# A change to a kernel

A Trainium2 kernel in raw Bass. Each change is traced through the code before it is run; then its result is given, and at the end why.

## The inputs

From the reference program:

~~~python
D_MODEL = 1024
BATCH = 1
SEQ = 1024
DEPTH = 2
DEC_BATCH = 8
DEC_SEQ = 1
PAST_LEN = 256
PAGE_SIZE = 128
MLSTM_HEADS = 4
MLSTM_DV = D_MODEL // 2 // MLSTM_HEADS
MLSTM_DK = MLSTM_DV // 2
MLSTM_CHUNK = 128
FOX_HEADS = 8
FOX_DH = D_MODEL // 2 // FOX_HEADS
Q_BLOCK = 128
RWKV_DH = 64
RWKV_HEADS = D_MODEL // RWKV_DH
RWKV_DECAY_RANK = 64
RWKV_A_RANK = 64
RWKV_G_RANK = 128
FFN_HIDDEN = -(-8 * D_MODEL // (3 * 256)) * 256
EPS = 1e-6
GN_EPS = 64e-5
IN_SIZES = (MLSTM_HEADS * MLSTM_DK, MLSTM_HEADS * MLSTM_DK, MLSTM_HEADS * MLSTM_DV, MLSTM_HEADS * MLSTM_DV,
            MLSTM_HEADS, MLSTM_HEADS, FOX_HEADS * FOX_DH, FOX_HEADS * FOX_DH, FOX_HEADS * FOX_DH, FOX_HEADS)
IN_COLS = sum(IN_SIZES)
MIX_WIDTH = MLSTM_HEADS * MLSTM_DV + FOX_HEADS * FOX_DH
kernel_name = 'mlstm_fox_rwkv7_hybrid_step'
~~~

The reference program's inputs, by name, type and shape:

~~~text
x_prompt: float32 [1, 1024, 1024]
x_sample: float32 [8, 1, 1024]
cache_fox_k: float32 [1, 20, 128, 8, 64]
cache_fox_v: float32 [1, 20, 128, 8, 64]
cache_fox_lf: float32 [1, 20, 128, 8]
state_mlstm_c: float32 [1, 8, 4, 64, 128]
state_mlstm_n: float32 [1, 8, 4, 64]
state_mlstm_m: float32 [1, 8, 4]
state_rwkv_s: float32 [1, 8, 16, 64, 64]
state_rwkv_shift: float32 [1, 8, 1024]
page_table: int32 [8, 2]
norm_g: float32 [2, 4, 1024]
hyb_w_in: float32 [1, 1024, 3088]
mlstm_i_bias: float32 [1, 4]
mlstm_f_bias: float32 [1, 4]
mlstm_out_g: float32 [1, 512]
fox_f_bias: float32 [1, 8]
hyb_w_out: float32 [1, 1024, 1024]
rwkv_mix: float32 [1, 6, 1024]
rwkv_w_r: float32 [1, 1024, 1024]
rwkv_w_k: float32 [1, 1024, 1024]
rwkv_w_v: float32 [1, 1024, 1024]
rwkv_w_o: float32 [1, 1024, 1024]
rwkv_w0: float32 [1, 1024]
rwkv_w1: float32 [1, 1024, 64]
rwkv_w2: float32 [1, 64, 1024]
rwkv_a0: float32 [1, 1024]
rwkv_a1: float32 [1, 1024, 64]
rwkv_a2: float32 [1, 64, 1024]
rwkv_g1: float32 [1, 1024, 128]
rwkv_g2: float32 [1, 128, 1024]
rwkv_k_k: float32 [1, 1024]
rwkv_k_a: float32 [1, 1024]
rwkv_r_k: float32 [1, 16, 64]
rwkv_ln_w: float32 [1, 1024]
rwkv_ln_b: float32 [1, 1024]
ffn_w_gate: float32 [2, 1024, 2816]
ffn_w_up: float32 [2, 1024, 2816]
ffn_w_down: float32 [2, 2816, 1024]
~~~

## The kernel

This version passes the check below. Parts that the changes do not touch are left out, as marked.

~~~python
import math
from contextlib import ExitStack
import numpy as np
import concourse.bass as bass
from concourse import mybir
F32 = mybir.dt.float32
F32R = mybir.dt.float32r
I32 = mybir.dt.int32
ALU = mybir.AluOpType
ACT = mybir.ActivationFunctionType
AX = mybir.AxisListType
P = 128
D = 1024
TP = 1024
NS = 8
T = TP + NS
KT = D // P
# ... lines 18 to 28 left out
FH, DH = 8, 64
RH = 16
NPAGES, PAGE = 2, 128
BIG = 1.0e30
START = 1
LN2 = math.log(2.0)
class Steps:
    def __init__(self, sem, names):
        self.sem, self.names = sem, list(names)
    def __getitem__(self, name):
        return self.names.index(name) + 1
    def of(self, name, n):
        return n * len(self.names) + self[name]
    def chain(self, eng, ins, name, n=None):
        ins.then_inc(self.sem, 1)
        eng.wait_ge(self.sem, (self[name] if n is None else self.of(name, n)) + START)
class Order:
    def __init__(self, sem, names, ahead, first, end, items):
        self.sem, self.value, self.done = sem, {}, 0
# ... lines 48 to 57 left out
def decoder_step(nc, io):
    with ExitStack() as ctx:
# ... lines 60 to 65 left out
        def sb(name, shape, dt=F32):
            return nc.alloc_sbuf_tensor_at(name, shape, dt, offset=take(4 * int(np.prod(shape[1:]))))
        sems = []
        def sem(name):
            sems.append(ctx.enter_context(nc.semaphore(name)))
            return sems[-1]
# ... lines 72 to 74 left out
        def dram(name, shape):
            return nc.dram_tensor(name, shape, F32, kind="Internal").ap()
        ident = sb("ident", [P, P])
        ones = sb("ones", [P, P])
        base_xT = take(KT * T * 4)
        xT = nc.alloc_sbuf_tensor_at("xT", [P, KT, T], F32, offset=base_xT)
# ... lines 81 to 87 left out
        EPS_C, ONE_C, SHIFT_C, GN_C = (cst[:, i:i + 1] for i in range(4))
        SIZE = {"hl": 2 * KT * T * 4, "o": KT * T * 4, "h": KT * T * 4, "s": 5 * T * 4}
        base = {r: take(n) for r, n in SIZE.items()}
        small = [take(544), 544]
        def at(region, name, shape, offset, dt=F32):
# ... lines 93 to 109 left out
        ROW = T * 4
# ... lines 111 to 115 left out
        sq = at("s", "sq", [P, 2, T], 0)
# ... lines 117 to 122 left out
        PS = ctx.enter_context(nc.psum_tensor("PS", [P, 8, 512], F32))
# ... lines 124 to 185 left out
        def load_x_sync(sp):
# ... lines 187 to 191 left out
            for name, shape in (("norm_g", "l i (k p) -> (l i k) p"), ("rwkv_mix", "o i (k p) -> (o i k) p"),
# ... lines 193 to 195 left out
                src = io[name].rearrange(shape or "o (k p) -> (o k) p", **({"h": 2} if "h d" in shape else {"p": P}))
# ... lines 197 to 230 left out
        def x_copy(eng_copy, half, t):
            src = PS[:, 2 * (t % 2) + half, :].rearrange("p (k n) -> p k n", k=4)
# ... lines 233 to 353 left out
        def load_w(sp, u, k, src, dst=None):
# ... lines 355 to 384 left out
        def load_pairs(sp, name, pairs, w, c0=0, k_off=0):
# ... lines 386 to 389 left out
        def store_scalar(act, name, pairs, dst, row0, s0, func=ACT.Copy, k_off=0):
# ... lines 391 to 528 left out
        def gates_gpsimd(pool):
# ... lines 530 to 538 left out
            pool.affine_select(out=mask_st[:, :], in_=mask_st[:, :], compare_op=ALU.is_ge, fill=BIG,
                               base=0, pattern=[[1, P]], channel_multiplier=-1).then_inc(gp, 1)
            pool.affine_select(out=mask_ts[:, :], in_=mask_ts[:, :], compare_op=ALU.is_ge, fill=-BIG,
                               base=0, pattern=[[-1, P]], channel_multiplier=1).then_inc(gp, 1)
# ... lines 543 to 640 left out
        BH = NS * MH
# ... lines 642 to 649 left out
        def packer(region, start=0):
            off = [start]
            def put(name, shape, dt=F32):
                a = off[0]
                off[0] += (4 * int(np.prod(shape[1:])) + 31) // 32 * 32
                places[name] = (region, a, off[0])
                return at(region, name, shape, a, dt)
            return put
        put = packer("h", 9216)
# ... lines 659 to 664 left out
        put = packer("o", 28992)
        d_h, d_hn, d_sq = put("d_h", [BH, DV]), put("d_hn", [BH, DV]), put("d_sq", [BH, DV])
        put = packer("o", 31040)
# ... lines 668 to 673 left out
        put = packer("h", 1024)
# ... lines 675 to 737 left out
        def sample_gpsimd(pool):
# ... lines 739 to 741 left out
            EP.chain(pool, pool.affine_select(out=d_tri[:, :], in_=ones[:, :], compare_op=ALU.is_ge, fill=0.0,
                                              base=-1, pattern=[[-1, P]], channel_multiplier=1), "tri")
            for name, base, m in (("s1", 0, 1), ("s2", R4 - 1, -1)):
                EP.chain(pool, pool.affine_select(out=d_spread[:, :], in_=d_spread[:, :], compare_op=ALU.is_ge, fill=0.0,
                                                  base=base, pattern=[[m, P]], channel_multiplier=-m * R4), name)
            for name, base, m in (("g1", 0, 1), ("g2", R4 - 1, -1)):
                EP.chain(pool, pool.affine_select(out=d_gather[:, :], in_=d_gather[:, :], compare_op=ALU.is_ge, fill=0.0,
                                                  base=base, pattern=[[-m * R4, BH]], channel_multiplier=m), name)
# ... lines 750 to 786 left out
        def sample_vector(dve, x):
            c = lambda ins, name: EV.chain(dve, ins, name)
            tt, ts, stt = nc.vector.tensor_tensor, nc.vector.tensor_scalar, nc.vector.scalar_tensor_tensor
# ... lines 790 to 812 left out
                c(nc.vector.tensor_reduce(d_par[:, DV:DV + 1], d_t4[:, :], AX.X, ALU.add), "ns")
# ... lines 814 to 824 left out
                dve.wait_ge(EA.sem, EA["rs"] + START)
# ... lines 826 to 831 left out
        def hybrid_sync(sp):
            def weights(t):
# ... lines 834 to 1002 left out
        def hybrid_vector(dve):
            tt, stt = nc.vector.tensor_tensor, nc.vector.scalar_tensor_tensor
# ... lines 1005 to 1209 left out
        def fox_tensor(pe):
# ... lines 1211 to 1213 left out
            def turn_kv(p, n, h):
                ring_free(pe, f"{n}{p}.{h}")
                src = (fx_in_v if n == "v" else fx_in_k)[p % 2]
# ... lines 1217 to 1332 left out
        def fox_scalar(act):
            def keep_kv(p, n, h):
                name = f"{n}{p}.{h}"
                dst = (fx_vt if n == "v" else fx_kt)[p % 2]
# ... lines 1337 to 1402 left out
        def fox_vector(dve):
# ... lines 1404 to 1420 left out
            def sample(j):
                c = lambda ins, name: FV.chain(dve, ins, name)
                tt, ts, stt = nc.vector.tensor_tensor, nc.vector.tensor_scalar, nc.vector.scalar_tensor_tensor
# ... lines 1424 to 1501 left out
        rw = dram("rw", [6 * D, T])
        RW = {n: i * D for i, n in enumerate("rkvsag")}
        mix2 = dram("mix2", [D, T])
# ... lines 1505 to 1511 left out
        NZ = 4
# ... lines 1513 to 1515 left out
        z_out = [sem(f"z_out{i}") for i in range(NZ)]
        xkeep = dram("xkeep", [P, KT * T])
        MIXES = (("w", 1), ("a", 4), ("g", 5), ("r", 0), ("k", 2), ("v", 3))
        LORA = (("w", "wa", slice(0, 64), ACT.Tanh, "s"), ("a", "wa", slice(64, 128), ACT.Copy, "a"),
# ... lines 1520 to 1610 left out
        def mixes_tensor(pe):
            def tile(n, u, k, full, also=lambda kt: None):
                pe.wait_ge(w_split[u], k + 1 + START)
                pe.wait_ge(psum_free[u], k + START)
                for kt in range(KT):
                    pe.wait_ge(act_ready, KT * (R0 + n) + kt + 1 + START)
                    for part, (w, x) in enumerate(((w_hi, act_hi), (w_hi, act_lo), (w_lo, act_hi))):
                        for c in range(NCH):
                            mm = nc.tensor.matmul(PS[:, 3 * u + c, 0:CH], w[:, u, kt, :], x[:, kt, CH * c:CH * c + CH],
                                                  start=(kt == 0 and part == 0), stop=(kt == KT - 1 and part == 2))
                    mm.then_inc(full if kt == KT - 1 else act_used, 1)
                    also(kt)
            def second(n, j):
                rows = LORA[n][2]
# ... lines 1625 to 1664 left out
        def mixes_scalar(act):
# ... lines 1666 to 1671 left out
            def first(n):
                m, pair, rows, func, _ = LORA[n]
# ... lines 1674 to 1684 left out
            def rounded(n):
                rows = LORA[n][2]
# ... lines 1687 to 1692 left out
            def keep(n, j):
# ... lines 1694 to 1700 left out
                dst = chunks(z_st[q % NZ][:, :])
# ... lines 1702 to 1753 left out
        def mixes_vector(dve):
            h0, a0 = KT * made(R0), KT * R0
            for g in range(KT * len(MIXES) + 1):
# ... lines 1757 to 1764 left out
                if g >= 1:
# ... lines 1766 to 1771 left out
                    if 1 <= n <= 3 and k == 1:
                        rows = LORA[n - 1][2]
                        dve.wait_ge(lora_hi_ready, n + START)
                        nc.vector.tensor_tensor(lora_lo[rows, :], lora[rows, :], lora_hi[rows, :].bitcast(F32), ALU.subtract).then_inc(lora_ready, 1)
        C0 = math.exp(-0.5)
        NG = 2
        GP = RH // 2 // NG
        GH = 2 * GP
        ITEMS = NT * NG
# ... lines 1781 to 1783 left out
        arenas = {"xT": [base_xT, base_xT + KT * ROW], "regions": [base["hl"], base["s"] + 3 * ROW], "weights": [slots["w_hi"], slots["w_lo"] + 2 * KT * P * 4]}
        def room(name, shape, arena="regions"):
            offset, end = arenas[arena]
            arenas[arena][0] += (4 * int(np.prod(shape[1:])) + 31) // 32 * 32
            assert arenas[arena][0] <= end, (name, arenas[arena][0] - end)
            return nc.alloc_sbuf_tensor_at(name, shape, F32, offset=offset)
# ... lines 1790 to 1799 left out
        t_V, t_B, t_K = (room(f"t_{n}", [P, slots_, W4]) for n, slots_ in (("V", 3), ("B", 2), ("K", 2)))
        g_N, g_AK, g_RB, g_RK = (room(f"g_{n}", [P, 2, GH, P]) for n in ("N", "AK", "RB", "RK"))
        i_nc, i_C = room("i_nc", [P, GH, 32]), room("i_C", [P, 5, GH, 32])
        i_X, i_T = room("i_X", [P, 2, 2, GH, 32]), room("i_T", [P, GH, 32])
        i_XT, i_Xa, i_T64 = room("i_XT", [P, GH, P]), room("i_Xa", [P, GH, DH]), room("i_T64", [P, GH, DH])
        q_rhs, q_u = room("q_rhs", [P, 2, GP, DH]), room("q_u", [P, 2, GP, DH])
        q_S = room("q_S", [P, NG, 2, GP, DH])
        q_y, q_sq, q_rs = (room(f"q_{n}", [P, GP, P], "weights") for n in ("y", "sq", "rs"))
        q_o = room("q_o", [P, 2, GP, P], "weights")
        m_reset = room("m_reset", [P, GP, P], "xT")
        m_strict, m_incl, m_bd64, m_cen, m_bd32 = (room(f"m_{n}", [P, P], "xT") for n in ("strict", "incl", "bd64", "cen", "bd32"))
# ... lines 1811 to 1824 stand in the diff
        BA = Order(sem("sc_act"), "t:s sq:s pe0:s iP:s D:n t4:i ln:s rs:s ysq:o t8:i yln:o yrs:o t16:i tV:s nc:s n:s t32:i tB:s w21:i x21:i t64:i y:n f:s tK:s t2:s rkc:s", AHEAD, -2, ITEMS + 1, ITEMS)
        BV = Order(sem("sc_dve"), "cs:s mid:s cc:s dm:n xs2:i x2:i rhs:n ss:s xs4:i x4:i u:n kkn:s A:s xs8:i x8:i yn:o st:n S:n B:s xs16:i x16:i K:s ct:s xi:s xt:s ak:s bv:s rb:s tr:i", AHEAD, -2, ITEMS + 1, ITEMS)
        BP = Order(sem("sc_pe"), "pAS:n pT4:i pkk:s pcen:o pX4:i pU:n pT8:i pvar:o pX8:i pBU:n ptV:s pT16:i pX16:i pN:s pT32:i pY:n pX32:i pAK:s ptB:s pT64:i pbon:s pRB:s pX64:i ptK:s pT2:s pRK:s pX2:s", AHEAD, -2, ITEMS + 1, ITEMS)
# ... lines 1828 to 1834 stand in the diff
        quad = lambda i: slice(32 * i, 32 * i + 32)
        item = lambda n: (n // NG, n % NG)
# ... lines 1837 to 1839 left out
        def per_pair(name, g):
            return vecs[:, VEC[name] + GP * g:VEC[name] + GP * g + GP].rearrange("p (q o) -> p q o", o=1).broadcast_to([P, GP, P])
        def per_col(name):
# ... lines 1843 to 1848 stand in the diff
            for i in range(NZ):
                sp.wait_ge(z_out[i], 16 * 24 // NZ + START)
            for u in range(2):
                sp.wait_ge(stored[u], 16 * (S0 + 8) + START)
            for k in range(-4, ITEMS + 1):
                n, o = k + 4, k - 1
                if n < ITEMS:
                    c, g = item(n)
                    part = lambda name: tile(rw[RW[name] + W4 * g:RW[name] + W4 * g + W4, P * c:P * c + P])
# ... lines 1858 to 1864 left out
                            sp.wait_ge(stored[u], 16 * (S0 + 8 + GP // 2 * (g + 1)) + START)
                    for name in "vg":
# ... lines 1867 to 1878 stand in the diff
                    sp.dma_start(tile(mix2[W4 * g:W4 * g + W4, P * c:P * c + P]), q_o[:, o % 2, :, :]).then_inc(out_st[o % 2], 16)
            for g in range(NG):
                sp.wait_ge(SC["s_copied"], g + 1 + START)
                sp.dma_start(io["p_rwkv_s"][0, 0, GH * g:GH * g + GH].rearrange("h v k -> v h k"),
                             s_kept[g].rearrange("v (h k) -> v h k", k=DH)).then_inc(SC["s_out"], 16)
# ... lines 1884 to 1890 stand in the diff
            for m in (2, 4, 8, 16, 32, 64):
                view = d_bd[m][:, :].rearrange("p (q i) -> p q i", i=m)
                GM.chain(pool, pool.affine_select(out=view, in_=ones[:, :].rearrange("p (q i) -> p q i", i=m), compare_op=ALU.is_ge, fill=0.0,
                                                  base=0, pattern=[[-m, P // m], [0, m]], channel_multiplier=1), f"bd{m}a")
                GM.chain(pool, pool.affine_select(out=view, in_=view, compare_op=ALU.is_ge, fill=0.0,
                                                  base=m - 1, pattern=[[m, P // m], [0, m]], channel_multiplier=-1), f"bd{m}b")
            GM.chain(pool, pool.affine_select(out=m_strict[:, :], in_=ones[:, :], compare_op=ALU.is_ge, fill=0.0,
                                              base=-1, pattern=[[1, P]], channel_multiplier=-1), "strict")
        def levels_gpsimd(pool):
# ... lines 1900 to 1903 left out
            GM.chain(pool, pool.affine_select(out=m_incl[:, :], in_=ones[:, :], compare_op=ALU.is_ge, fill=0.0,
                                              base=0, pattern=[[1, P]], channel_multiplier=-1), "incl")
# ... lines 1906 to 1908 left out
        def masks_vector(dve):
            tt, ts = nc.vector.tensor_tensor, nc.vector.tensor_scalar
# ... lines 1911 to 1916 left out
        def scan_gpsimd(pool):
# ... lines 1918 to 1920 left out
            pool.sem_inc(SC["region"], 1)
            GM.chain(pool, pool.memset(q_S[:, :, 0, :, :], 0.0), "S")
            for k in range(-2, ITEMS + 1):
                s, i, o = k + 2, k + 1, k - 1
                if s < ITEMS:
# ... lines 1926 to 1929 left out
                        pool.wait_ge(BV.sem, BV.of("kkn", s - 1))
# ... lines 1931 to 1938 left out
                    tt(f_kp[:, :, :], f_in["k"][:, x, :, :], f_t[:, :, :], ALU.mult).then_inc(BG.sem, BG.turn("kp", s))
                    pool.wait_ge(BG.sem, BG.of("kp", s))
                    tt(f_rk[:, :, :], f_rk[:, :, :], f_kp[:, :, :], ALU.mult).then_inc(BG.sem, BG.turn("rk", s))
# ... lines 1942 to 1945 left out
                    tt(f_R[:, s % 3, :, :], f_in["r"][:, x, :, :], f_Pe[:, :, 1:P + 1], ALU.mult).then_inc(BG.sem, BG.turn("R", s))
                    pool.wait_ge(BV.sem, BV.of("kkn", s))
                    if s:
# ... lines 1949 to 1955 stand in the diff
                    pool.wait_ge(BV.sem, BV.of("yn", o))
                    if o >= 2:
# ... lines 1958 to 1960 left out
                    tt(q_o[:, o % 2, :, :], q_o[:, o % 2, :, :], f_e[:, o % 4, :, :], ALU.add).then_inc(BG.sem, BG.turn("o", o))
                if 0 <= i < ITEMS:
# ... lines 1963 to 1965 left out
                    spread = lambda w, blocks: i_X[:, i % 2, w, :, :].rearrange("p h (r t) -> p h r t", r=1).broadcast_to([P, GH, blocks, 32])
# ... lines 1967 to 1969 left out
                if s < ITEMS:
                    g, x = s % NG, s % 2
                    bv = f_e[:, s % 4, :, :]
                    pool.wait_ge(BV.sem, BV.of("bv", s))
                    pool.wait_ge(in_b[s % 2], 32 * (s // 2 + 1) + START)
                    tt(bv, bv, per_pair("rwkv_ln_b", g), ALU.add).then_inc(BG.sem, BG.turn("ea", s))
# ... lines 1976 to 1979 left out
        def scan_tensor(pe):
# ... lines 1981 to 2006 left out
            for k in range(-2, ITEMS + 1):
# ... lines 2008 to 2010 left out
                S = q_S[:, n % NG, (n // NG) % 2, :, :]
# ... lines 2012 to 2016 left out
                        pe.wait_ge(BV.sem, BV.of("S", n - 1))
# ... lines 2018 to 2030 left out
                    pe.wait_ge(BA.sem, BA.of("sq", s))
# ... lines 2032 to 2034 left out
                        pe.wait_ge(ZV.sem, ZV["ss"] + START)
                    if k == 3:
                        pe.wait_ge(ZV.sem, ZV["bv"] + START)
# ... lines 2038 to 2046 left out
                    pe.wait_ge(BV.sem, BV.of("tr", n))
# ... lines 2048 to 2063 left out
                        pe.wait_ge(BV.sem, BV.of("ss", s))
# ... lines 2065 to 2081 left out
                        pe.wait_ge(BV.sem, BV.of("ss", s))
# ... lines 2083 to 2141 left out
                    pe.wait_ge(BG.sem, BG.of("rk", s))
                    pe.wait_ge(BA.sem, BA.of("tB", s))
                    sums(m_bd64, f_rk, 4).then_inc(BP.sem, BP.turn("pbon", s))
                    pe.wait_ge(BG.sem, BG.of("R", s))
# ... lines 2146 to 2154 left out
                    pe.wait_ge(BV.sem, BV.of("bv", s))
# ... lines 2156 to 2162 left out
                        pe.wait_ge(BV.sem, BV.of("tr", i))
# ... lines 2164 to 2167 left out
                        pe.wait_ge(ZA.sem, ZA["sq"] + START)
                        mm(PS[:, 4, 0:8 * NS], m_bd64[:, :], z_ns[:, :, :].rearrange("p k t -> p (k t)"), start=True, stop=True).then_inc(ZT.sem, 1)
                    else:
                        pe.wait_ge(ZV.sem, ZV["rk"] + START)
                        mm(PS[:, 4, 0:8 * NS], m_bd64[:, :], z_rk[:, :, :].rearrange("p k t -> p (k t)"), start=True, stop=True).then_inc(ZT.sem, 1)
            pe.wait_ge(BV.sem, BV.of("S", ITEMS - 1))
# ... lines 2174 to 2177 left out
        def scan_scalar(act):
            AC = nc.scalar.activation
            nc.scalar.preload_act_table_set("natural_log_exp_and_others")
            act.wait_ge(SC["region"], 1 + START)
            for k in range(-2, ITEMS + 1):
# ... lines 2183 to 2189 left out
                if live_s:
# ... lines 2191 to 2193 left out
                        act.wait_ge(BG.sem, BG.of("kp", s - 1))
# ... lines 2195 to 2198 left out
                    if s:
                        act.wait_ge(BV.sem, BV.of("kkn", s - 1))
                    AC(f_ns[:, :, :], f_kk[:, :, :], ACT.Square).then_inc(BA.sem, BA.turn("sq", s))
                    act.wait_ge(BV.sem, BV.of("cc", s))
                    if s:
                        act.wait_ge(BV.sem, BV.of("A", s - 1))
                        act.wait_ge(BG.sem, BG.of("R", s - 1))
                        act.wait_ge(BV.sem, BV.of("K", s - 1))
                    AC(f_Pe[:, :, 1:P + 1], f_cs[:, :, :], ACT.Exp, scale=-C0)
                    AC(f_Pe[:, :, 0:1], c_mid[:, s % 4, :].rearrange("p (q o) -> p q o", o=1), ACT.Exp, scale=C0).then_inc(BA.sem, BA.turn("pe0", s))
                    AC(f_iP[:, :, :], f_cs[:, :, :], ACT.Exp, scale=C0).then_inc(BA.sem, BA.turn("iP", s))
# ... lines 2210 to 2215 stand in the diff
                if k == 1:
                    act.wait_ge(ZV.sem, ZV["ss"] + START)
                    AC(z_ns[:, :, :], z_ns[:, :, :], ACT.Ln, scale=2.0 ** 20).then_inc(ZA.sem, 1)
                    act.wait_ge(ZA.sem, ZA["ln"] + START)
                    AC(z_ns[:, :, :], z_ns[:, :, :], ACT.Exp, scale=-0.5, bias=SHIFT_C).then_inc(ZA.sem, 1)
                if live_i:
                    keep_T(4)
                if live_s:
                    act.wait_ge(BV.sem, BV.of("ss", s))
                    AC(f_ns[:, :, :], f_ns[:, :, :], ACT.Ln, scale=2.0 ** 20).then_inc(BA.sem, BA.turn("ln", s))
                    act.wait_ge(BA.sem, BA.of("ln", s))
                    AC(f_ns[:, :, :], f_ns[:, :, :], ACT.Exp, scale=-0.5, bias=SHIFT_C).then_inc(BA.sem, BA.turn("rs", s))
# ... lines 2228 to 2269 left out
                if live_s:
# ... lines 2271 to 2273 left out
                    for q in range(GP):
                        ins = AC(f_f[:, s % 4, q, :], f_in["g"][:, x, q, :], ACT.Identity, scale=vec("rwkv_ln_w", GP * g + q))
# ... lines 2276 to 2278 left out
                    keep_T(2)
                    act.wait_ge(BP.sem, BP.of("pRK", s))
                    nc.scalar.copy(g_RK[:, x, :, :], two_banks(0)).then_inc(BA.sem, BA.turn("rkc", s))
# ... lines 2282 to 2287 stand in the diff
            dve.wait_ge(SC["region"], 1 + START)
            for k in range(-2, ITEMS + 1):
                s, i, n, o = k + 2, k + 1, k, k - 1
                live_s, live_i, live_n, live_o = s < ITEMS, 0 <= i < ITEMS, 0 <= n < ITEMS, 0 <= o
                g, x = s % NG, s % 2
                def add_X(m):
                    dve.wait_ge(BP.sem, BP.of(f"pX{m}", i))
                    X, XT = (wide(i_X[:, i % 2, w, :, :]) for w in range(2))
                    tt(X, PS[:, 3, 0:32 * GH], X, ALU.add).then_inc(BV.sem, BV.turn(f"xs{m}", i))
                    dve.wait_ge(BV.sem, BV.of(f"xs{m}", i))
                    nc.vector.transpose(XT, X).then_inc(BV.sem, BV.turn(f"x{m}", i))
                if live_s:
# ... lines 2300 to 2302 left out
                    nc.vector.tensor_tensor_scan(wide(f_cs[:, :, :]), wide(m_reset[:, :, :]), wide(f_in["s"][:, x, :, :]), 0.0, ALU.mult, ALU.add).then_inc(BV.sem, BV.turn("cs", s))
                    dve.wait_ge(BV.sem, BV.of("cs", s))
                    ts(column(c_mid[:, s % 4, :]), f_cs[:, :, P - 1:P], 0.5, None, ALU.mult).then_inc(BV.sem, BV.turn("mid", s))
                    dve.wait_ge(BV.sem, BV.of("mid", s))
                    tt(f_cs[:, :, :], f_cs[:, :, :], column(c_mid[:, s % 4, :]).broadcast_to([P, GP, P]), ALU.subtract).then_inc(BV.sem, BV.turn("cc", s))
                if live_n:
                    if n:
                        dve.wait_ge(BA.sem, BA.of("D", n - 1))
                    if live_s:
                        tt(c_dm[:, :], c_mid[:, n % 4, :], c_mid[:, s % 4, :], ALU.add).then_inc(BV.sem, BV.turn("dm", n))
# ... lines 2313 to 2319 stand in the diff
                    dve.wait_ge(ZT.sem, ZT["ss"] + START)
                    ts(z_ns[:, :, :], PS[:, 4, 0:8 * NS].rearrange("p (k t) -> p k t", t=NS), 1e-24, None, ALU.max).then_inc(ZV.sem, 1)
                if k == 2:
                    dve.wait_ge(ZA.sem, ZA["rs"] + START)
                    ZV.chain(dve, tt(z_kk[:, :, :], z_kk[:, :, :], z_ns[:, :, :], ALU.mult), "kkn")
                    tt(z_b[:, :, :], z_kk[:, :, :], z_in["a"][:, :, :], ALU.mult).then_inc(ZV.sem, 1)
                    dve.wait_ge(ZP.sem, ZP["rk"] + START)
                    tt(z_rk[:, :, :], z_rk[:, :, :], z_kp[:, :, :], ALU.mult).then_inc(ZV.sem, 1)
# ... lines 2328 to 2338 stand in the diff
                if live_i:
                    add_X(4)
                if live_n:
                    dve.wait_ge(BP.sem, BP.of("pU", n))
                    nc.vector.tensor_copy(q_u[:, :, :, :].rearrange("p e q v -> p (e q v)"), PS[:, 6, :]).then_inc(BV.sem, BV.turn("u", n))
                if live_s:
                    dve.wait_ge(BA.sem, BA.of("rs", s))
                    tt(f_kk[:, :, :], f_kk[:, :, :], f_ns[:, :, :], ALU.mult).then_inc(BV.sem, BV.turn("kkn", s))
# ... lines 2347 to 2352 stand in the diff
                    dve.wait_ge(BA.sem, BA.of("yrs", o))
                    tt(q_y[:, :, :], bank(5), q_rs[:, :, :], ALU.mult).then_inc(BV.sem, BV.turn("yn", o))
                if live_n:
# ... lines 2356 to 2358 left out
                    tt(new, PS[:, 7, 0:DH * GP].rearrange("p (q v) -> p q v", v=DH), q_S[:, gn, cn % 2, :, :], ALU.add).then_inc(BV.sem, BV.turn("st", n))
                    dve.wait_ge(BV.sem, BV.of("st", n))
                    dve.wait_ge(BA.sem, BA.of("D", n))
                    tt(new, new, column(c_D[:, n % 2, :]).broadcast_to([P, GP, DH]), ALU.mult).then_inc(BV.sem, BV.turn("S", n))
                if live_s:
                    dve.wait_ge(BG.sem, BG.of("b", s))
                    dve.wait_ge(BA.sem, BA.of("iP", s))
# ... lines 2366 to 2371 stand in the diff
                        dve.wait_ge(BP.sem, BP.of("pRK", s - 1))
                    tt(f_K[:, :, :], f_kp[:, :, :], f_iP[:, :, :], ALU.mult).then_inc(BV.sem, BV.turn("K", s))
                    dve.wait_ge(BA.sem, BA.of("nc", s))
                    tt(i_C[:, :, :, :], i_nc[:, :, :].rearrange("p (o h) t -> p o h t", o=1).broadcast_to([P, 5, GH, 32]),
                       m_lev[:, :, :].rearrange("p l (o t) -> p l o t", o=1).broadcast_to([P, 5, GH, 32]), ALU.mult).then_inc(BV.sem, BV.turn("ct", s))
                    dve.wait_ge(BV.sem, BV.of("ct", s))
                    tt(i_X[:, x, 1, :, :], i_C[:, 0, :, :], every(m_ic, GH), ALU.add).then_inc(BV.sem, BV.turn("xi", s))
                    dve.wait_ge(BV.sem, BV.of("xi", s))
# ... lines 2380 to 2385 left out
                    tt(f_e[:, s % 4, :, :], bank(4), f_in["v"][:, x, :, :], ALU.mult).then_inc(BV.sem, BV.turn("bv", s))
                    dve.wait_ge(BP.sem, BP.of("pRB", s))
                    tt(g_RB[:, x, :, :], two_banks(0), every(m_incl, GH), ALU.mult).then_inc(BV.sem, BV.turn("rb", s))
# ... lines 2389 to 2480 stand in the diff
        y_stored = sem("y_stored")
        def y_tensor(pe):
            pe.wait_ge(x_ready, 4 * KT + START)
            for t in range(NT + 1):
                for half in range(2):
# ... lines 2486 to 2488 left out
                    for k in range(4):
                        mm = nc.tensor.transpose(PS[0:n, half, P * k:P * k + P], xT[:, 4 * half + k, P * t:P * t + n], ident[:, :])
# ... lines 2491 to 2511 left out
        def _(sp):
# ... lines 2513 to 2522 left out
            out_weights(sp, "out0", w_out, range(1, 4))
            ffn_sync(sp, 0)
            shift_sync(sp)
# ... lines 2526 to 2532 stand in the diff
            ffn_sync(sp, 1)
            y_sync(sp)
        @block.gpsimd
# ... lines 2536 to 2549 left out
        def _(pe):
# ... lines 2551 to 2558 left out
            ffn_tensor(pe, 0, 2)
            stats_tensor(pe, 3)
            stats_tensor(pe, 4)
# ... lines 2562 to 2568 stand in the diff
            ffn_tensor(pe, 1, 10)
            stats_tensor(pe, 7)
            y_tensor(pe)
        @block.scalar
        def _(act):
# ... lines 2574 to 2581 left out
            stats_scalar(act, 2, xT, lambda eng, k: eng.wait_ge(x_ready, 0 * KT + k + 1 + START))
            split_scalar(act, 2)
            ffn_scalar(act, 0, 3)
            stats_scalar(act, 4, xT, lambda eng, k: eng.wait_ge(x_ready, 1 * KT + k + 1 + START))
# ... lines 2586 to 2592 stand in the diff
            split_scalar(act, 10)
            ffn_scalar(act, 1, 7)
            y_copy(act, 0, nc.scalar.copy)
        @block.vector
        def _(dve):
# ... lines 2598 to 2608 left out
            ffn_vector(dve, 0, 2, 3)
            add_normed_vector(dve, 3, 1)
# ... lines 2611 to 2617 stand in the diff
            split_vector(dve, 10, normed(dve, 6))
            ffn_vector(dve, 1, 10, 7)
            add_normed_vector(dve, 7, 3)
            y_copy(dve, 1, nc.vector.tensor_copy)
_INS = ['x_prompt', 'x_sample', 'cache_fox_k', 'cache_fox_v', 'cache_fox_lf', 'state_mlstm_c', 'state_mlstm_n',
    'state_mlstm_m', 'state_rwkv_s', 'state_rwkv_shift', 'page_table', 'norm_g', 'hyb_w_in', 'mlstm_i_bias',
    'mlstm_f_bias', 'mlstm_out_g', 'fox_f_bias', 'hyb_w_out', 'rwkv_mix', 'rwkv_w_r', 'rwkv_w_k', 'rwkv_w_v',
    'rwkv_w_o', 'rwkv_w0', 'rwkv_w1', 'rwkv_w2', 'rwkv_a0', 'rwkv_a1', 'rwkv_a2', 'rwkv_g1', 'rwkv_g2',
    'rwkv_k_k', 'rwkv_k_a', 'rwkv_r_k', 'rwkv_ln_w', 'rwkv_ln_b', 'ffn_w_gate', 'ffn_w_up', 'ffn_w_down']
# ... lines 2627 to 2632 left out
def kernel(**inputs):
# ... lines 2634 to 2638 left out
    arrays, io = {}, {}
    for name in _INS:
        a = _np.ascontiguousarray(inputs[name])
        arrays[f"in_{name}_dram"] = a
        io[name] = nc.dram_tensor(f"in_{name}_dram", a.shape, _mybir.dt.from_np(a.dtype), kind="ExternalInput").ap()
    for i, (name, shape) in enumerate(_OUTS):
        io[name] = nc.dram_tensor(f"out_{i}_dram", shape, _mybir.dt.float32, kind="ExternalOutput").ap()
# ... lines 2646 to 2648 left out
~~~

## The check

Each version is built for the chip and then run in the instruction-level simulator with its race detector on. The run must end, and the outputs must be finite and agree with the reference within bounds. A version can fail by a data race, a semaphore race, a deadlock, NaN or inf, wrong values, a read of memory that it has not written, or a refusal by the build. The simulator fills memory that was never written with NaN and refuses most reads of bytes that still belong to an earlier tile.

## Change 1, to the kernel above

~~~diff
--- before.py
+++ after.py
@@ -1811,14 +1811,29 @@
         m_lev, m_ic = room("m_lev", [P, 5, 32], "xT"), room("m_ic", [P, 32], "xT")
         c_mid, c_dm, c_D = room("c_mid", [P, 4, GP]), room("c_dm", [P, GP]), room("c_D", [P, 2, GP])
         c_oka = room("c_oka", [P, 8], "xT")
-        z_in = {n: room(f"z_{n}", [P, 8, NS]) for n in "rkav"}
-        z_kk, z_ns, z_b, z_kp, z_rk, z_bv = (room(f"z_{n}", [P, 8, NS]) for n in "kk ns b kp rk bv".split())
+        z_in = {n: room(f"z_{n}", [P, 8, NS]) for n in "ka"}
+        z_ns, z_rk = room("z_ns", [P, 8, NS]), room("z_rk", [P, 8, NS])
+        EN = "srvgpkbewl"
+        z_all = room("z_all", [P, len(EN), 8, NS], "xT")
+        z_in.update({n: z_all[:, EN.index(n), :, :] for n in "srvg"})
+        z_kp, z_kk, z_b, z_bv, z_lnw, z_lnb = (z_all[:, EN.index(n), :, :] for n in "pkbewl")
+        HD, VP = RH * NS, 4
+        VR = DH // VP
+        e_t = room("e_t", [HD, VR, DH], "weights")
+        e_S = room("e_S", [HD, DH, DH])
+        arenas["regions"][1] = base["s"] + SIZE["s"]
+        e_tr, e_all = room("e_tr", [P, len(EN), 2, 32]), room("e_all", [HD, len(EN), DH])
+        e_sa, e_y, e_sq, e_yt = (room(n, [HD, DH], "weights") for n in ("e_sa", "e_y", "e_sq", "e_yt"))
+        e_mu, e_var, e_ln, e_rs = (room(n, [HD, 1], "weights") for n in ("e_mu", "e_var", "e_ln", "e_rs"))
+        R = {n: e_all[:, i, :] for i, n in enumerate(EN)}
+        e_S_in, e_rows_in, e_out = sem("e_S_in"), sem("e_rows_in"), sem("e_out")
+        QA = Steps(sem("e_act"), "w sq ln rs".split())
+        QV = Steps(sem("e_dve"), [f"{x}.{v}" for v in range(VP) for x in "ta sa sw sb s1 vk s2 tr y".split()] + "mu1 mu2 yc yw yb ye yg yt".split())
         s_kept = [buf[half(0), :, :, :].rearrange("v e q k -> v (e q k)") for buf in (q_rhs, q_u)]
         d_bd = {m: nc.alloc_sbuf_tensor_at(f"d_bd{m}", [P, P], F32, offset=free_at["v"] + 2048 + 512 * i) for i, m in enumerate((2, 4, 8, 16))}
         d_lev = {m: nc.alloc_sbuf_tensor_at(f"d_lev{m}", [P, P], F32, offset=free_at["g"] + 512 * i) for i, m in enumerate((1, 2, 4, 8, 16))}
         d_bd[1], d_bd[32], d_bd[64] = ident, m_bd32, m_bd64
-        rsam = dram("rsam", [4, D, NS])
-        SC = {n: sem(f"sc_{n}") for n in "region s_out z_in z_out s_turned s_copied".split()}
+        SC = {n: sem(f"sc_{n}") for n in "region s_out z_in s_turned s_copied".split()}
         in_a, in_b, out_st = ([sem(f"sc_{n}{x}") for x in range(2)] for n in ("in_a", "in_b", "out_st"))
         AHEAD = {"s": 2, "i": 1, "n": 0, "o": -1}
         BG = Order(sem("sc_pool"), "kk0:s rrk:s kp:s rk:s R:s b:s be:o o:o xad:i diag:i ea:s e:s rkm:s", AHEAD, -2, ITEMS + 1, ITEMS)
@@ -1828,7 +1843,7 @@
         ZP = Steps(sem("z_pool"), "kk rk".split())
         ZA = Steps(sem("z_act"), "sq ln rs".split())
         ZT = Steps(sem("z_pe"), "ss bon".split())
-        ZV = Steps(sem("z_dve"), "k1 kp ss kkn b rk bv".split())
+        ZV = Steps(sem("z_dve"), "lnw lnb k1 kp ss kkn b rk bv tr".split())
         GM = Steps(sem("b_masks"), [f"bd{m}{x}" for m in (2, 4, 8, 16, 32, 64) for x in "ab"] + ["strict"] + [f"{x}{m}" for m in (1, 2, 4, 8, 16) for x in ("lev", "up")]
                    + "incl cen ones reset S".split())
         VM = Steps(sem("b_ic_done"), "i0 l0 l1 l2 l3 l4 cen oka".split())
@@ -1843,6 +1858,8 @@
             return vecs[:, VEC[name]:VEC[name] + 8].rearrange("p (k o) -> p k o", o=1).broadcast_to([P, 8, NS])
         def every(mask, n):
             return mask[:, :].rearrange("p (o t) -> p o t", o=1).broadcast_to([P, n, mask.shape[1]])
+        def state_rows(state, j):
+            return state[0].rearrange("b (kb k4 e) v k -> kb e k4 b (v k)", kb=2, e=2)[j // 2, j % 2]
         def scan_sync(sp):
             tile = lambda ap: ap.rearrange("(q p) t -> p q t", p=P)
             sp.wait_ge(VM.sem, len(VM.names) + START)
@@ -1867,12 +1884,21 @@
                         sp.dma_start(f_in[name][:, n % 2, :, :], part(name)).then_inc(in_b[n % 2], 16)
                 if n == 1:
                     sp.wait_ge(SC["region"], 1 + START)
-                    for name in "rkav":
+                    for name in "rkavsg":
                         sp.dma_start(z_in[name][:, :, :], tile(rw[RW[name]:RW[name] + D, TP:T])).then_inc(SC["z_in"], 16)
-                if k == 4:
-                    sp.wait_ge(ZV.sem, ZV["bv"] + START)
-                    for i, src in enumerate((z_kp, z_kk, z_b, z_bv)):
-                        sp.dma_start(tile(rsam[i]), src[:, :, :]).then_inc(SC["z_out"], 16)
+                if k == 1:
+                    for j in range(4):
+                        sp.dma_start(e_S[32 * j:32 * j + 32, :, :], state_rows(io["state_rwkv_s"], j)).then_inc(e_S_in, 16)
+                if k == 5:
+                    sp.wait_ge(ZV.sem, ZV["tr"] + START)
+                    for q in range(4):
+                        for kb in range(2):
+                            sp.dma_start(e_all[64 * kb + 32 * (q // 2):64 * kb + 32 * (q // 2) + 32, :, 32 * (q % 2):32 * (q % 2) + 32],
+                                         e_tr[32 * q:32 * q + 32, :, kb, :]).then_inc(e_rows_in, 16)
+                if k == ITEMS - 1:
+                    sp.wait_ge(QV.sem, QV[f"s2.{VP - 1}"] + START)
+                    for j in range(4):
+                        sp.dma_start(state_rows(io["s_rwkv_s"], j), e_S[32 * j:32 * j + 32, :, :]).then_inc(e_out, 16)
                 if o >= 0:
                     c, g = item(o)
                     sp.wait_ge(BG.sem, BG.of("o", o))
@@ -1884,7 +1910,12 @@
             sp.wait_ge(SC["s_out"], 16 * NG + START)
             for x in range(2):
                 sp.wait_ge(out_st[x], 16 * (ITEMS // 2) + START)
-            sp.wait_ge(SC["z_out"], 64 + START)
+            sp.wait_ge(QV.sem, QV["yt"] + START)
+            rows = mix2[:, TP:T].rearrange("(kb k4 e dh r) b -> kb e dh r k4 b", kb=2, k4=4, e=2, dh=2)
+            for j in range(4):
+                for dh in range(2):
+                    sp.dma_start(rows[j // 2, j % 2, dh], e_yt[32 * j:32 * j + 32, 32 * dh:32 * dh + 32].rearrange("r (k b) -> r k b", b=NS)).then_inc(e_out, 16)
+            sp.wait_ge(e_out, 16 * 12 + START)
         def blocks_gpsimd(pool):
             for i in range(NZ):
                 pool.wait_ge(z_out[i], 16 * 24 // NZ + START)
@@ -1949,7 +1980,7 @@
                         pool.wait_ge(BV.sem, BV.of("B", s - 1))
                     tt(f_b[:, :, :], f_kk[:, :, :], f_in["a"][:, x, :, :], ALU.mult).then_inc(BG.sem, BG.turn("b", s))
                 if k == -1:
-                    pool.wait_ge(SC["z_in"], 64 + START)
+                    pool.wait_ge(SC["z_in"], 96 + START)
                     tt(z_kk[:, :, :], z_in["k"][:, :, :], per_col("rwkv_k_k"), ALU.mult).then_inc(ZP.sem, 1)
                     tt(z_rk[:, :, :], z_in["r"][:, :, :], per_col("rwkv_r_k"), ALU.mult).then_inc(ZP.sem, 1)
                 if 0 <= o:
@@ -2210,6 +2241,14 @@
                 if live_n:
                     act.wait_ge(BV.sem, BV.of("dm", n))
                     AC(c_D[:, n % 2, :], c_dm[:, :], ACT.Exp, scale=-C0).then_inc(BA.sem, BA.turn("D", n))
+                if k == 6:
+                    act.wait_ge(e_rows_in, 16 * 8 + START)
+                    AC(R["s"], R["s"], ACT.Exp, scale=-C0).then_inc(QA.sem, 1)
+                if k == ITEMS - 1:
+                    act.wait_ge(QV.sem, QV["yc"] + START)
+                    QA.chain(act, AC(e_sq[:, :], e_y[:, :], ACT.Square, accum_out=e_var[:, :]), "sq")
+                    QA.chain(act, AC(e_ln[:, :], e_var[:, :], ACT.Ln, scale=1.0 / DH, bias=GN_C), "ln")
+                    QA.chain(act, AC(e_rs[:, :], e_ln[:, :], ACT.Exp, scale=-0.5), "rs")
                 if k == 0:
                     act.wait_ge(ZP.sem, ZP["kk"] + START)
                     AC(z_ns[:, :, :], z_kk[:, :, :], ACT.Square).then_inc(ZA.sem, 1)
@@ -2282,6 +2321,52 @@
             for g in range(NG):
                 act.wait_ge(SC["s_turned"], g + 1 + START)
                 nc.scalar.copy(s_kept[g], PS[0:DH, 6 + g, :]).then_inc(SC["s_copied"], 1)
+        def sample_update(dve, j):
+            if not 0 <= j < 9 * VP:
+                return
+            tt = nc.vector.tensor_tensor
+            v, o = divmod(j, 9)
+            rows = slice(VR * v, VR * v + VR)
+            S, t = e_S[:, rows, :], e_t[:, :, :]
+            by_k = lambda ap: ap.rearrange("p (o k) -> p o k", o=1).broadcast_to([HD, VR, DH])
+            by_v = lambda ap: ap[:, rows].rearrange("p (v o) -> p v o", o=1).broadcast_to([HD, VR, DH])
+            c = lambda ins, name: QV.chain(dve, ins, f"{name}.{v}")
+            if j == 0:
+                dve.wait_ge(e_S_in, 64 + START)
+                dve.wait_ge(e_rows_in, 16 * 8 + START)
+                dve.wait_ge(QA.sem, QA["w"] + START)
+            if o == 0:
+                c(tt(t, S, by_k(R["k"]), ALU.mult), "ta")
+            if o == 1:
+                c(nc.vector.tensor_reduce(e_sa[:, rows], t, AX.X, ALU.add), "sa")
+            if o == 2:
+                c(tt(S, S, by_k(R["s"]), ALU.mult), "sw")
+            if o == 3:
+                c(tt(t, by_v(e_sa), by_k(R["b"]), ALU.mult), "sb")
+            if o == 4:
+                c(tt(S, S, t, ALU.subtract), "s1")
+            if o == 5:
+                c(tt(t, by_v(R["v"]), by_k(R["p"]), ALU.mult), "vk")
+            if o == 6:
+                c(tt(S, S, t, ALU.add), "s2")
+            if o == 7:
+                c(tt(t, S, by_k(R["r"]), ALU.mult), "tr")
+            if o == 8:
+                c(nc.vector.tensor_reduce(e_y[:, rows], t, AX.X, ALU.add), "y")
+        def sample_mean(dve):
+            c = lambda ins, name: QV.chain(dve, ins, name)
+            c(nc.vector.tensor_reduce(e_mu[:, :], e_y[:, :], AX.X, ALU.add), "mu1")
+            c(nc.vector.tensor_scalar(e_mu[:, :], e_mu[:, :], 1.0 / DH, None, ALU.mult), "mu2")
+            c(nc.vector.tensor_scalar(e_y[:, :], e_y[:, :], e_mu[:, :], None, ALU.subtract), "yc")
+        def sample_norm(dve):
+            tt = nc.vector.tensor_tensor
+            c = lambda ins, name: QV.chain(dve, ins, name)
+            dve.wait_ge(QA.sem, QA["rs"] + START)
+            c(tt(e_y[:, :], e_y[:, :], R["w"], ALU.mult), "yw")
+            c(nc.vector.scalar_tensor_tensor(e_y[:, :], e_y[:, :], e_rs[:, :], R["l"], ALU.mult, ALU.add), "yb")
+            c(tt(e_y[:, :], e_y[:, :], R["e"], ALU.add), "ye")
+            c(tt(e_y[:, :], e_y[:, :], R["g"], ALU.mult), "yg")
+            c(nc.vector.transpose(e_yt[:, :], e_y[:, :]), "yt")
         def scan_vector(dve):
             tt, ts, stt = nc.vector.tensor_tensor, nc.vector.tensor_scalar, nc.vector.scalar_tensor_tensor
             column = lambda ap: ap.rearrange("p (q o) -> p q o", o=1)
@@ -2313,7 +2398,9 @@
                     else:
                         nc.vector.tensor_copy(c_dm[:, :], c_mid[:, n % 4, :]).then_inc(BV.sem, BV.turn("dm", n))
                 if k == -1:
-                    dve.wait_ge(SC["z_in"], 64 + START)
+                    dve.wait_ge(SC["z_in"], 96 + START)
+                    ZV.chain(dve, nc.vector.tensor_copy(z_lnw[:, :, :], per_col("rwkv_ln_w")), "lnw")
+                    ZV.chain(dve, nc.vector.tensor_copy(z_lnb[:, :, :], per_col("rwkv_ln_b")), "lnb")
                     ZV.chain(dve, stt(z_kp[:, :, :], z_in["a"][:, :, :], 1.0, per_col("rwkv_k_a"), ALU.subtract, ALU.mult), "k1")
                     ZV.chain(dve, stt(z_kp[:, :, :], z_kp[:, :, :], 1.0, z_in["k"][:, :, :], ALU.add, ALU.mult), "kp")
                 if k == 1:
@@ -2328,11 +2415,18 @@
                 if k == 3:
                     dve.wait_ge(ZT.sem, ZT["bon"] + START)
                     tt(z_bv[:, :, :], PS[:, 4, 0:8 * NS].rearrange("p (k t) -> p k t", t=NS), z_in["v"][:, :, :], ALU.mult).then_inc(ZV.sem, 1)
+                if k == 4:
+                    dve.wait_ge(ZV.sem, ZV["bv"] + START)
+                    nc.vector.transpose(e_tr[:, :, :, :].rearrange("p n c r -> p (n c r)"), z_all[:, :, :, :].rearrange("p n k t -> p (n k t)")).then_inc(ZV.sem, 1)
+                if k == ITEMS - 1:
+                    sample_mean(dve)
                 if live_i:
                     add_X(2)
+                sample_update(dve, 4 * (k - 6))
                 if live_n:
                     dve.wait_ge(BP.sem, BP.of("pAS", n))
                     nc.vector.tensor_copy(q_rhs[:, :, :, :].rearrange("p e q v -> p e (q v)"), PS[:, 6:8, 0:DH * GP]).then_inc(BV.sem, BV.turn("rhs", n))
+                sample_update(dve, 4 * (k - 6) + 1)
                 if live_s:
                     dve.wait_ge(BP.sem, BP.of("pkk", s))
                     ts(f_ns[:, :, :], bank(4), 1e-24, None, ALU.max).then_inc(BV.sem, BV.turn("ss", s))
@@ -2347,6 +2441,9 @@
                     dve.wait_ge(BV.sem, BV.of("kkn", s))
                     dve.wait_ge(BA.sem, BA.of("pe0", s))
                     stt(f_A[:, x, :, :], f_kk[:, :, :], -1.0, f_Pe[:, :, 0:P], ALU.mult, ALU.mult).then_inc(BV.sem, BV.turn("A", s))
+                sample_update(dve, 4 * (k - 6) + 2)
+                if k == ITEMS - 1:
+                    sample_norm(dve)
                 if live_i:
                     add_X(8)
                 if live_o:
@@ -2366,6 +2463,7 @@
                     tt(f_B[:, :, :], f_b[:, :, :], f_iP[:, :, :], ALU.mult).then_inc(BV.sem, BV.turn("B", s))
                 if live_i:
                     add_X(16)
+                sample_update(dve, 4 * (k - 6) + 3)
                 if live_s:
                     dve.wait_ge(BG.sem, BG.of("kp", s))
                     if s:
@@ -2389,92 +2487,6 @@
                 if live_i:
                     dve.wait_ge(BP.sem, BP.of("pX64", i))
                     nc.vector.tensor_copy(i_XT[half(0), :, DH:P], PS[half(0), 3, :].rearrange("p (h t) -> p h t", t=DH)).then_inc(BV.sem, BV.turn("tr", i))
-        QN = "srvgpkbe"
-        HD = RH * NS
-        put = packer("h")
-        e_S, e_t = put("e_S", [HD, DH, DH]), put("e_t", [HD, DH, DH])
-        put = packer("hl")
-        e_fm = put("e_fm", [P, 8, KT, NS])
-        e_tm = put("e_tm", [NS, 8, D])
-        e_rows = {n: put(f"e_{n}", [HD, DH]) for n in QN}
-        e_w, e_sa, e_y, e_sq, e_lnw, e_lnb = (put(n, [HD, DH]) for n in ("e_w", "e_sa", "e_y", "e_sq", "e_lnw", "e_lnb"))
-        e_mu, e_var, e_ln, e_rs = (put(n, [HD, 1]) for n in ("e_mu", "e_var", "e_ln", "e_rs"))
-        e_yT = put("e_yT", [DH, RH, NS])
-        e_fm_in, e_S_in, e_par_in, e_rows_in, e_out = (sem(s) for s in ("e_fm_in", "e_S_in", "e_par_in", "e_rows_in", "e_out"))
-        QT = Steps(sem("e_pe"), "t0 t1 yt".split())
-        QA = Steps(sem("e_act"), "k0 k1 w sq ln rs yk".split())
-        QV = Steps(sem("e_dve"), "ta sa sw sb s1 vk s2 tr y mu1 mu2 yc yw yb ye yg".split())
-        def rwd_sync(sp):
-            tile = lambda ap: ap.rearrange("(k p) t -> p k t", p=P)
-            for i, n in enumerate(QN[0:4]):
-                sp.dma_start(e_fm[:, i, :, :], tile(rw[RW[n]:RW[n] + D, TP:T])).then_inc(e_fm_in, 16)
-            for i in range(4):
-                sp.dma_start(e_fm[:, 4 + i, :, :], tile(rsam[i])).then_inc(e_fm_in, 16)
-            sp.dma_start(e_S[:, :, :], io["state_rwkv_s"][0].rearrange("b h v k -> (b h) v k")).then_inc(e_S_in, 16)
-            for dst, name in ((e_lnw, "rwkv_ln_w"), (e_lnb, "rwkv_ln_b")):
-                for b in range(NS):
-                    sp.dma_start(dst[RH * b:RH * b + RH, :], io[name].rearrange("o (h d) -> (o h) d", d=DH)).then_inc(e_par_in, 16)
-            for r in range(2):
-                sp.wait_ge(QA.sem, QA[f"k{r}"] + START)
-                for i, n in enumerate(QN[4 * r:4 * r + 4]):
-                    sp.dma_start(e_rows[n][:, :], e_tm[:, 4 * r + i, :]).then_inc(e_rows_in, 16)
-            sp.wait_ge(QV.sem, QV["s2"] + START)
-            sp.dma_start(io["s_rwkv_s"][0].rearrange("b h v k -> (b h) v k"), e_S[:, :, :]).then_inc(e_out, 16)
-            sp.wait_ge(QA.sem, QA["yk"] + START)
-            sp.dma_start(mix2[:, TP:T].rearrange("(h d) t -> d h t", d=DH), e_yT[:, :, :]).then_inc(e_out, 16)
-            sp.wait_ge(e_out, 32 + START)
-        def rwd_tensor(pe):
-            for r in range(2):
-                if r:
-                    pe.wait_ge(QA.sem, QA["k0"] + START)
-                pe.wait_ge(e_fm_in, 16 * 8 + START)
-                for i in range(4 * KT):
-                    mm = nc.tensor.transpose(PS[0:NS, i // 4, P * (i % 4):P * (i % 4) + P], e_fm[:, 4 * r + i // KT, i % KT, :], ident[:, :])
-                mm.then_inc(QT.sem, 1)
-            pe.wait_ge(QV.sem, QV["yg"] + START)
-            pe.wait_ge(QA.sem, QA["k1"] + START)
-            nc.tensor.transpose(PS[0:DH, 0, 0:HD], e_y[:, :], ident[:, :]).then_inc(QT.sem, 1)
-        def rwd_scalar(act):
-            for r in range(2):
-                act.wait_ge(QT.sem, QT[f"t{r}"] + START)
-                QA.chain(act, nc.scalar.copy(e_tm[:, 4 * r:4 * r + 4, :].rearrange("p i n -> p (i n)"), PS[0:NS, :, :].rearrange("p b n -> p (b n)")), f"k{r}")
-            act.wait_ge(e_rows_in, 16 * 8 + START)
-            QA.chain(act, nc.scalar.activation(e_w[:, :], e_rows["s"][:, :], ACT.Exp, scale=-C0), "w")
-            act.wait_ge(QV.sem, QV["yc"] + START)
-            QA.chain(act, nc.scalar.activation(e_sq[:, :], e_y[:, :], ACT.Square, accum_out=e_var[:, :]), "sq")
-            QA.chain(act, nc.scalar.activation(e_ln[:, :], e_var[:, :], ACT.Ln, scale=1.0 / DH, bias=GN_C), "ln")
-            QA.chain(act, nc.scalar.activation(e_rs[:, :], e_ln[:, :], ACT.Exp, scale=-0.5), "rs")
-            act.wait_ge(QT.sem, QT["yt"] + START)
-            QA.chain(act, nc.scalar.copy(e_yT[:, :, :], PS[0:DH, 0, 0:HD].rearrange("p (b h) -> p h b", b=NS)), "yk")
-        def rwd_vector(dve):
-            tt, ts, stt = nc.vector.tensor_tensor, nc.vector.tensor_scalar, nc.vector.scalar_tensor_tensor
-            c = lambda ins, name: QV.chain(dve, ins, name)
-            by_k = lambda ap: ap[:, :].rearrange("p (o k) -> p o k", o=1).broadcast_to([HD, DH, DH])
-            by_v = lambda ap: ap[:, :].rearrange("p (v o) -> p v o", o=1).broadcast_to([HD, DH, DH])
-            R = e_rows
-            S, t = e_S[:, :, :], e_t[:, :, :]
-            dve.wait_ge(e_S_in, 16 + START)
-            dve.wait_ge(e_rows_in, 16 * 8 + START)
-            c(tt(t, S, by_k(R["k"]), ALU.mult), "ta")
-            c(nc.vector.tensor_reduce(e_sa[:, :], t, AX.X, ALU.add), "sa")
-            dve.wait_ge(QA.sem, QA["w"] + START)
-            c(tt(S, S, by_k(e_w), ALU.mult), "sw")
-            c(tt(t, by_v(e_sa), by_k(R["b"]), ALU.mult), "sb")
-            c(tt(S, S, t, ALU.subtract), "s1")
-            c(tt(t, by_v(R["v"]), by_k(R["p"]), ALU.mult), "vk")
-            c(tt(S, S, t, ALU.add), "s2")
-            c(tt(t, S, by_k(R["r"]), ALU.mult), "tr")
-            c(nc.vector.tensor_reduce(e_y[:, :], t, AX.X, ALU.add), "y")
-            c(nc.vector.tensor_reduce(e_mu[:, :], e_y[:, :], AX.X, ALU.add), "mu1")
-            c(ts(e_mu[:, :], e_mu[:, :], 1.0 / DH, None, ALU.mult), "mu2")
-            c(ts(e_y[:, :], e_y[:, :], e_mu[:, :], None, ALU.subtract), "yc")
-            dve.wait_ge(QA.sem, QA["sq"] + START)
-            dve.wait_ge(e_par_in, 16 * 2 * NS + START)
-            c(tt(e_y[:, :], e_y[:, :], e_lnw[:, :], ALU.mult), "yw")
-            dve.wait_ge(QA.sem, QA["rs"] + START)
-            c(stt(e_y[:, :], e_y[:, :], e_rs[:, :], e_lnb[:, :], ALU.mult, ALU.add), "yb")
-            c(tt(e_y[:, :], e_y[:, :], R["e"][:, :], ALU.add), "ye")
-            c(tt(e_y[:, :], e_y[:, :], R["g"][:, :], ALU.mult), "yg")
         y_out = at("h", "y_out", [P, NT, D], 0)
         ys_out = at("s", "ys_out", [NS, D], 0)
         y_full, y_free = [sem("y_full0"), sem("y_full1")], [sem("y_free0"), sem("y_free1")]
@@ -2526,7 +2538,6 @@
             mixes_sync(sp)
             scan_sync(sp)
             out_weights(sp, "out1", kt_of("rwkv_w_o"), range(1))
-            rwd_sync(sp)
             mix_sync(sp, 1, mix2, range(4))
             sp.dma_start(xT[:, :, :].rearrange("p k t -> p (k t)"), xkeep[:, :]).then_inc(x_back, 16)
             out_weights(sp, "out1", kt_of("rwkv_w_o"), range(1, 4))
@@ -2562,7 +2573,6 @@
             shift_tensor(pe)
             mixes_tensor(pe)
             scan_tensor(pe)
-            rwd_tensor(pe)
             gemm_tensor(pe, "out1", 4, 9)
             stats_tensor(pe, 5)
             stats_tensor(pe, 6)
@@ -2586,7 +2596,6 @@
             shift_scalar(act)
             mixes_scalar(act)
             scan_scalar(act)
-            rwd_scalar(act)
             mix_split_scalar(act, 9, 1)
             keep_scalar(act, "out1", 5, 9)
             stats_scalar(act, 6, xT, lambda eng, k: eng.wait_ge(x_ready, 2 * KT + k + 1 + START))
@@ -2611,7 +2620,6 @@
             shift_vector(dve)
             mixes_vector(dve)
             scan_vector(dve)
-            rwd_vector(dve)
             mix_split_vector(dve, 9, 1)
             stats_vector(dve, 5)
             add_normed_vector(dve, 5, 2)
~~~

### Trace

1. The hunks, in order.
   - Allocation: `z_in` shrinks to "ka"; `z_all` [P,10,8,8] goes in the xT arena; `e_t` and the small `e_*` tiles go in "weights"; `e_S`, `e_tr`, `e_all` go in "regions", whose end moves from `3 * ROW` to the end of "s". `QA`, `QV`, `e_S_in`, `e_rows_in` and `e_out` are made here. `rsam` and `SC["z_out"]` go.
   - `ZV` gains lnw, lnb and tr. `state_rows` is new.
   - `scan_sync`: six z loads, state loads at k=1, row moves at k=5, state stores at k=15, `e_yt` stores at the end.
   - Pool: the z_in wait is 96. ACT: decay exp at k=6, statistics at k=15.
   - DVE: `sample_update`, `sample_mean`, `sample_norm`, the ln copies, and the transpose at k=4.
   - The `rwd_*` functions and their calls are removed.

2. z loads. `for name in "rkavsg"` issues 6 DMAs, 6*16 = 96, and both waiters ask 96 + START. Are rows "s" and "g" of `rw` already stored? `scan_sync` first waits on every `z_out[i]` for 16*24/4 = 96, four semaphores covering 24 tiles, the three lora outputs times 8. They are. The loads into `z_all` come after the `VM` and region waits, so xT-resident scratch from mask building is finished.

3. `ZV` order. DVE emits lnw, lnb, k1, kp at k=-1 (1..4), ss at 1 (5), kkn, b, rk at 2 (6..8), bv at 3 (9), tr at 4 (10). This matches the name list; the other engines wait by name. At k=4 the wait for 9 covers kp, kk, b, bv and both ln copies. The DMA slots s, r, v, g were covered by 96. All ten slots of `z_all` are therefore written before the transpose.

4. Transpose layout. The column is 64n + 8k + t. A 32-column block is (n, kb), holding 8*k4 + b. The Trainium skill's VectorE page states that the DVE transposes independent 32x32 blocks, so `e_tr[32q + 8*k4 + b, n, kb, r]` holds feature 128(4kb+k4) + 32q + r. Its head is 2(4kb+k4) + q//2 and its offset in the head 32(q%2) + r. The move writes partitions 64kb + 32(q//2) onward, columns 32(q%2) onward. For q=3, kb=1: rows 96..127, columns 32..63, e=1. Both input and output have 640 columns.

5. State layout. `state_rows(...)[j // 2, j % 2]` has kb=j//2, e=j%2 and rows (k4, b), so e_S partition 32j + 8k4 + b is head 2(4kb+k4)+e, as in step 4. The side shapes are [32,64,64] and [4,8,4096], 131072 elements each. The SBUF side steps partitions only in dim 0. The store uses the same mapping.

6. SP progress. At k=5 SP loads item 9, whose buffer waits concern item 7, handled by compute in trip 5. It then waits `ZV["tr"]`, done in trip 4, and issues 8 moves (128). ACT and DVE want 128 in trip 6. Can a cycle form? The printed SP waits at k=5 come from trips 4 and 5, and ACT's and DVE's first stop on the rows is in trip 6. The omitted buffer waits at 1858-1864 are unseen; nothing printed points beyond trip 5. No cycle appears.

7. ACT and DVE in trip 6. ACT passes D, which needs `dm`, issued by DVE before `sample_update(0)`. ACT then does `R["s"]` in place and sets QA to 1. DVE waits `e_S_in` 64 (four loads at k=1), the rows, and w. It reads `R["s"]` only at o=2. No race remains.

8. `sample_update` indices. k=6 gives j=0,1,2,3; k=10 gives 16..19; k=14 gives 32..35; k=5 gives -4..-1 and k=15 gives 36 up, which return. So 36 calls are chained in the list order 1..36. `s2.3` is j=33, value 34, in trip 14; SP waits for it at k=15. With v=3 the rows are 48..63 and `e_t` is [128,16,64]. Every step waits for the preceding one, so reuse of `e_t` is ordered.

9. Arithmetic. sa = S·kk, S*=w, S-=sa*b, S+=v*kp, y=S·r. The update of a v-slice depends only on its own rows, so splitting into four is exact. The k, s, b, p and r factors are unsliced in k; v and sa are sliced with `ap[:, rows]`.

10. Trip 15. DVE issues `dm`, then mu1, mu2, yc. ACT issues D, then waits yc, then sq, ln, rs (QA 2..4). DVE's next stops are pAS and then rs. Does ACT owe anything to PE's pAS while blocked on yc? DVE's mean precedes its pAS wait, so ACT is released regardless. `yw` overwrites `e_y` only after rs, hence after sq has read it. The engine's scale 1/DH and `GN_C` equal those of the removed path.

11. Output. `e_yt[32j + r, 32dh + 8k4 + b]` goes to `rows[kb, e, dh]` as [r, k4, b]; the feature is 128(4kb+k4)+64e+32dh+r. That is the feature named in step 4. Counts: 4 state stores plus 8 row stores = 12, 192, awaited before SP continues to `out_weights` and `mix_sync`. Thus all readers of regions, weights and xT are complete before SP continues.

12. Removed waits. `gemm_tensor` now follows the scan directly on PE. Old PSUM readers: bank 5 is finished through yn, then `BG` o, then SP; banks 6 and 7 through `s_copied` and `s_out`. The new activations come from `mix_sync`, after those waits; the gemm's own wait is in omitted lines. Its operands come only from that load.

13. Operands. The new DVE operations start at partition 0 with SBUF inputs, so no pair straddles quadrants. fp32 transposes and [P,1] scalars have printed precedents with the same forms. Exp, Ln and Square belong with the loaded set. No GpSimd instruction touches PSUM.

14. Space. The printed part of "weights" is 6144 + 4096 + 4096 + 1024 + 128 = 15488 bytes against 16384 if the two 8192-byte slots adjoin. xT gains 2560 in 33024. "regions" gains 16384 + 5120 less 2048; its f_ tiles are left out, so no total can be formed. Does anything in rows 3 and 4 of "s" live through the scan? The occupants are omitted, and the printed lines name no such reader; `e_tr` is first written at trip 4.

15. Forecast: the riskiest access is the cross-layout move into `e_all` read by DVE in trip 6, closed by `dve.wait_ge(e_rows_in, 16 * 8 + START)` and the matching index mapping. The remaining doubt is the extended "s" region and its space. No fault followed from the printed code, so a pass is expected.

Verdict before the run: it passes the check (chance of passing: 82 in 100).

### Result

The version passed the check.

## Why change 1 passed

A near version read memory that it had not written, or went out of bounds:

~~~text
RuntimeError: Attempt to read data for sbuf tensor e_y_265 (id: 222) accessed memory that's potentially conflicting with
  - w_lo_54 (line 85, 
~~~

From that version to this one:

~~~diff
--- before.py
+++ after.py
@@ -2464,4 +2464,5 @@
                 if live_i:
                     add_X(16)
+                sample_update(dve, 4 * (k - 6) + 3)
                 if live_s:
                     dve.wait_ge(BG.sem, BG.of("kp", s))
@@ -2469,5 +2470,4 @@
                         dve.wait_ge(BP.sem, BP.of("pRK", s - 1))
                     tt(f_K[:, :, :], f_kp[:, :, :], f_iP[:, :, :], ALU.mult).then_inc(BV.sem, BV.turn("K", s))
-                    sample_update(dve, 4 * (k - 6) + 3)
                     dve.wait_ge(BA.sem, BA.of("nc", s))
                     tt(i_C[:, :, :, :], i_nc[:, :, :].rearrange("p (o h) t -> p o h t", o=1).broadcast_to([P, 5, GH, 32]),
~~~

The easiest place to break was the last slice of the sample update. `ITEMS` is 16, so `live_s` (`s < ITEMS`, `s = k + 2`) holds only up to k=13. At k=14 the call `sample_update(dve, 4 * (k - 6) + 3)` has j=35, that is v=3, o=8: the `tensor_reduce` named `y.3`, the only writer of `e_y[:, 48:64]` before the mean.

In this version the call stands after `add_X(16)`, outside both `if` blocks, so it runs at k=14. In trip 15 `sample_mean` then reads all of `e_y` after 36 chained updates.

In the near version the call stood inside `if live_s:`, after the `"K"` product. At k=14 it was skipped, and columns 48 to 63 still held the "weights" arena's earlier contents. The message reports a read of `e_y` conflicting with `w_lo`; the reader is likely `mu1`, the first read of `e_y`. By the code, the `QV` count would also have stayed one short, so the wait after `mu1` for 37 + START could not be met; not run, since the read stopped first.

The deciding rule comes from the checker as the message shows it: for most reads, the bytes must have been written last under their tile's name. The trip arithmetic comes from the code.

On a chip. No chip run of this version is shown, and a pass in the simulator leaves that open.

The trace in hindsight. The forecast was right. Step 8 decided it: k=14 gives j=32..35 and all 36 calls are issued. It never named the guard `live_s`, which is false at k=14, as what would drop j=35.

Step 10 is false: "DVE's next stops are pAS and then rs". The wait for `pU` at n=15 stands between them.

Step 14 is false: "less 2048". Ten `z_` tiles of 256 bytes became four in "regions", so 1536 bytes left.

Step 12 is false where it says of the gemm "Its operands come only from that load": `mix_sync` brings the activations, while the weights come from the `out_weights(sp, "out1", ...)` calls. Both are issued after `scan_sync`, so the order it argues for does not change.

Steps 6, 12 and 14 rested on left-out lines: the load waits, the gemm's own wait, and the occupants of "s". The pass settles that the space fits and, for the simulator, that no read it checks met bytes there last written under another tile's name, and that the waits do not deadlock.

To carry over. When work is spread over the trips of a pipelined loop, evaluate the enclosing guard at the last trip that must issue a piece, and check that the final slice is written before the first read of the whole tile.
